# Weight staging buffer loaded in two halves per block, with one DMA semaphore per slot and half

A Trainium2 kernel in raw Bass, reviewed for correctness before it was run.

## The reference

~~~python
import jax, jax.numpy as jnp
from jax import lax
import numpy as np
D_MODEL = 1024
BATCH = 1
SEQ = 256
DEPTH = 2
DEC_BATCH = 8
DEC_SEQ = 4
PAST_LEN = 2048
PAGE_SIZE = 128
N_MEM = 256
D_CONV = D_MODEL // 2
CONV_K = 3
LRU_WIDTH = D_MODEL // 2
LRU_BLOCKS = 8
LRU_BLOCK = LRU_WIDTH // LRU_BLOCKS
LRU_CONV_K = 4
LRU_C = 8.0
ATT_HEADS = 4
ATT_HEAD_DIM = 128
ATT_WIDTH = ATT_HEADS * ATT_HEAD_DIM
N_BRANCH = 3
D_FF = 2816
IN_SPLITS = [D_CONV, D_CONV, D_CONV, LRU_WIDTH, LRU_WIDTH, ATT_WIDTH, N_BRANCH * D_MODEL]
IN_COLS = sum(IN_SPLITS)
IN_OFFSETS = [int(v) for v in np.cumsum(IN_SPLITS)[:-1]]
DN_ALPHA = (2.0 * DEPTH) ** 0.25
DN_BETA = (8.0 * DEPTH) ** -0.25
LN_EPS = 1e-5
kernel_name = "hybrid_conv_rglru_memattn_decoder_step"
def _layernorm(x, g, b):
    xf = x.astype(jnp.float32)
    mu = jnp.mean(xf, axis=-1, keepdims=True)
    var = jnp.mean(jnp.square(xf - mu), axis=-1, keepdims=True)
    y = (xf - mu) * lax.rsqrt(var + LN_EPS) * g.astype(jnp.float32) + b.astype(jnp.float32)
    return y.astype(x.dtype)
def _swiglu(x, wg, wu, wd):
    return (jax.nn.silu(x @ wg) * (x @ wu)) @ wd
def _causal_dwconv(u, buf, w):
    k = w.shape[0]
    t = u.shape[1]
    ext = jnp.concatenate([buf.astype(u.dtype), u], axis=1)
    y = ext[:, 0:t] * w[0]
    for j in range(1, k):
        y = y + ext[:, j:j + t] * w[j]
    return y, ext[:, t:]
def _block_diag(x, w):
    xs = x.reshape(x.shape[:-1] + (LRU_BLOCKS, LRU_BLOCK))
    return jnp.einsum('btnk,nkj->btnj', xs, w).reshape(x.shape)
def _lin_combine(c1, c2):
    a1, b1 = c1
    a2, b2 = c2
    return a1 * a2, a2 * b1 + b2
def _rg_lru(xc, h0, wa, ba, wx, bx, lam):
    r = jax.nn.sigmoid((_block_diag(xc, wa) + ba).astype(jnp.float32))
    i = jax.nn.sigmoid((_block_diag(xc, wx) + bx).astype(jnp.float32))
    log_a = -LRU_C * r * jax.nn.softplus(-lam.astype(jnp.float32))
    a = jnp.exp(log_a)
    b = jnp.sqrt(-jnp.expm1(2.0 * log_a)) * (i * xc.astype(jnp.float32))
    a_cum, b_cum = lax.associative_scan(_lin_combine, (a, b), axis=1)
    h = a_cum * h0.astype(jnp.float32)[:, None, :] + b_cum
    return h.astype(xc.dtype), h[:, -1].astype(h0.dtype)
def _mixer(x, k_mem, v_mem, conv_buf, lru_buf, h0, w_in, conv_w, conv_out,
           lru_conv_w, lru_conv_b, lru_wa, lru_ba, lru_wx, lru_bx, lru_lambda,
           lru_out, att_out, w_o):
    bsz, t, _ = x.shape
    z = x @ w_in
    cv, cb, cc, lx, lg, q, gl = jnp.split(z, IN_OFFSETS, axis=-1)
    u, new_conv = _causal_dwconv(cc * cv, conv_buf, conv_w)
    y_conv = (cb * u) @ conv_out
    xc, new_lru_buf = _causal_dwconv(lx, lru_buf, lru_conv_w)
    xc = xc + lru_conv_b
    h, h_last = _rg_lru(xc, h0, lru_wa, lru_ba, lru_wx, lru_bx, lru_lambda)
    y_lru = (h * jax.nn.gelu(lg)) @ lru_out
    qh = q.reshape(bsz, t, ATT_HEADS, ATT_HEAD_DIM)
    s = jnp.einsum('bthd,bmhd->bhtm', qh, k_mem).astype(jnp.float32) * (ATT_HEAD_DIM ** -0.5)
    p = jax.nn.softmax(s, axis=-1).astype(x.dtype)
    o = jnp.einsum('bhtm,bmhd->bthd', p, v_mem).reshape(bsz, t, ATT_WIDTH)
    y_att = o @ att_out
    g = jax.nn.sigmoid(gl).reshape(bsz, t, N_BRANCH, D_MODEL)
    merged = g[:, :, 0] * y_conv + g[:, :, 1] * y_lru + g[:, :, 2] * y_att
    return merged @ w_o, new_conv, new_lru_buf, h_last
def _layer(x, k_mem, v_mem, conv_buf, lru_buf, h0, W):
    (ln1_g, ln1_b, ln2_g, ln2_b, ln3_g, ln3_b,
     ffn1_wg, ffn1_wu, ffn1_wd, ffn2_wg, ffn2_wu, ffn2_wd,
     w_in, conv_w, conv_out, lru_conv_w, lru_conv_b, lru_wa, lru_ba, lru_wx, lru_bx,
     lru_lambda, lru_out, att_out, w_o) = W
    x = _layernorm(DN_ALPHA * x + 0.5 * _swiglu(x, ffn1_wg, ffn1_wu, ffn1_wd), ln1_g, ln1_b)
    m, new_conv, new_lru_buf, h_last = _mixer(
        x, k_mem, v_mem, conv_buf, lru_buf, h0, w_in, conv_w, conv_out,
        lru_conv_w, lru_conv_b, lru_wa, lru_ba, lru_wx, lru_bx, lru_lambda,
        lru_out, att_out, w_o)
    x = _layernorm(DN_ALPHA * x + m, ln2_g, ln2_b)
    x = _layernorm(DN_ALPHA * x + 0.5 * _swiglu(x, ffn2_wg, ffn2_wu, ffn2_wd), ln3_g, ln3_b)
    return x, new_conv, new_lru_buf, h_last
def setup_inputs(seed: int = 0) -> dict:
    key = jax.random.key(seed)
    ks = jax.random.split(key, 40)
    f32 = jnp.float32
    nrm = lambda k, shape, s: jax.random.normal(k, shape, f32) * s
    d = DEPTH
    u = jax.random.uniform(ks[0], (d, LRU_WIDTH), f32, 0.9, 0.999)
    a0 = u ** (1.0 / LRU_C)
    lru_lambda = jnp.log(a0) - jnp.log1p(-a0)
    return {
        "x_prompt": nrm(ks[1], (BATCH, SEQ, D_MODEL), 1.0),
        "x_sample": nrm(ks[2], (DEC_BATCH, DEC_SEQ, D_MODEL), 1.0),
        "cache_mem_k": nrm(ks[3], (d, DEC_BATCH, N_MEM, ATT_HEADS, ATT_HEAD_DIM), 1.0),
        "cache_mem_v": nrm(ks[4], (d, DEC_BATCH, N_MEM, ATT_HEADS, ATT_HEAD_DIM), DN_BETA),
        "state_conv": nrm(ks[5], (d, DEC_BATCH, CONV_K - 1, D_CONV), 1.0),
        "state_lru_conv": nrm(ks[6], (d, DEC_BATCH, LRU_CONV_K - 1, LRU_WIDTH), 1.0),
        "state_lru_h": nrm(ks[7], (d, DEC_BATCH, LRU_WIDTH), 0.5),
        "mem_prompt": nrm(ks[8], (BATCH, N_MEM, D_MODEL), 1.0),
        "ln1_g": 1.0 + nrm(ks[9], (d, D_MODEL), 0.02),
        "ln1_b": nrm(ks[10], (d, D_MODEL), 0.02),
        "ln2_g": 1.0 + nrm(ks[11], (d, D_MODEL), 0.02),
        "ln2_b": nrm(ks[12], (d, D_MODEL), 0.02),
        "ln3_g": 1.0 + nrm(ks[13], (d, D_MODEL), 0.02),
        "ln3_b": nrm(ks[14], (d, D_MODEL), 0.02),
        "ffn1_wg": nrm(ks[15], (d, D_MODEL, D_FF), D_MODEL ** -0.5),
        "ffn1_wu": nrm(ks[16], (d, D_MODEL, D_FF), D_MODEL ** -0.5),
        "ffn1_wd": nrm(ks[17], (d, D_FF, D_MODEL), DN_BETA * D_FF ** -0.5),
        "ffn2_wg": nrm(ks[18], (d, D_MODEL, D_FF), D_MODEL ** -0.5),
        "ffn2_wu": nrm(ks[19], (d, D_MODEL, D_FF), D_MODEL ** -0.5),
        "ffn2_wd": nrm(ks[20], (d, D_FF, D_MODEL), DN_BETA * D_FF ** -0.5),
        "w_in": nrm(ks[21], (d, D_MODEL, IN_COLS), D_MODEL ** -0.5),
        "conv_w": nrm(ks[22], (d, CONV_K, D_CONV), CONV_K ** -0.5),
        "conv_out": nrm(ks[23], (d, D_CONV, D_MODEL), DN_BETA * D_CONV ** -0.5),
        "lru_conv_w": nrm(ks[24], (d, LRU_CONV_K, LRU_WIDTH), LRU_CONV_K ** -0.5),
        "lru_conv_b": nrm(ks[25], (d, LRU_WIDTH), 0.02),
        "lru_wa": nrm(ks[26], (d, LRU_BLOCKS, LRU_BLOCK, LRU_BLOCK), LRU_BLOCK ** -0.5),
        "lru_ba": nrm(ks[27], (d, LRU_WIDTH), 0.02),
        "lru_wx": nrm(ks[28], (d, LRU_BLOCKS, LRU_BLOCK, LRU_BLOCK), LRU_BLOCK ** -0.5),
        "lru_bx": nrm(ks[29], (d, LRU_WIDTH), 0.02),
        "lru_lambda": lru_lambda,
        "lru_out": nrm(ks[30], (d, LRU_WIDTH, D_MODEL), DN_BETA * LRU_WIDTH ** -0.5),
        "w_k_mem": nrm(ks[31], (d, D_MODEL, ATT_WIDTH), D_MODEL ** -0.5),
        "w_v_mem": nrm(ks[32], (d, D_MODEL, ATT_WIDTH), DN_BETA * D_MODEL ** -0.5),
        "att_out": nrm(ks[33], (d, ATT_WIDTH, D_MODEL), DN_BETA * ATT_WIDTH ** -0.5),
        "w_o": nrm(ks[34], (d, D_MODEL, D_MODEL), DN_BETA * D_MODEL ** -0.5),
    }
def reference(x_prompt, x_sample, cache_mem_k, cache_mem_v, state_conv, state_lru_conv,
              state_lru_h, mem_prompt, ln1_g, ln1_b, ln2_g, ln2_b, ln3_g, ln3_b,
              ffn1_wg, ffn1_wu, ffn1_wd, ffn2_wg, ffn2_wu, ffn2_wd, w_in, conv_w,
              conv_out, lru_conv_w, lru_conv_b, lru_wa, lru_ba, lru_wx, lru_bx,
              lru_lambda, lru_out, w_k_mem, w_v_mem, att_out, w_o):
    dt = x_prompt.dtype
    bp = x_prompt.shape[0]
    weights = (ln1_g, ln1_b, ln2_g, ln2_b, ln3_g, ln3_b,
               ffn1_wg, ffn1_wu, ffn1_wd, ffn2_wg, ffn2_wu, ffn2_wd,
               w_in, conv_w, conv_out, lru_conv_w, lru_conv_b, lru_wa, lru_ba, lru_wx, lru_bx,
               lru_lambda, lru_out, att_out, w_o)
    xp = x_prompt
    xs = x_sample
    p_k, p_v, p_conv, p_lconv, p_h = [], [], [], [], []
    s_conv, s_lconv, s_h = [], [], []
    for l in range(DEPTH):
        W = tuple(w[l] for w in weights)
        k_mem = (mem_prompt @ w_k_mem[l]).reshape(bp, N_MEM, ATT_HEADS, ATT_HEAD_DIM)
        v_mem = (mem_prompt @ w_v_mem[l]).reshape(bp, N_MEM, ATT_HEADS, ATT_HEAD_DIM)
        conv0 = jnp.zeros((bp, CONV_K - 1, D_CONV), dt)
        lconv0 = jnp.zeros((bp, LRU_CONV_K - 1, LRU_WIDTH), dt)
        h0 = jnp.zeros((bp, LRU_WIDTH), dt)
        xp, nc, nl, nh = _layer(xp, k_mem, v_mem, conv0, lconv0, h0, W)
        p_k.append(k_mem)
        p_v.append(v_mem)
        p_conv.append(nc)
        p_lconv.append(nl)
        p_h.append(nh)
        xs, sc, sl, sh = _layer(xs, cache_mem_k[l], cache_mem_v[l], state_conv[l],
                                state_lru_conv[l], state_lru_h[l], W)
        s_conv.append(sc)
        s_lconv.append(sl)
        s_h.append(sh)
    return (xp, xs,
            jnp.stack(p_k), jnp.stack(p_v), jnp.stack(p_conv), jnp.stack(p_lconv), jnp.stack(p_h),
            jnp.stack(s_conv), jnp.stack(s_lconv), jnp.stack(s_h))
_drawn_inputs = setup_inputs
def setup_inputs(seed=0):
    import zlib
    import numpy as np
    out = dict(_drawn_inputs(seed))
    spreads = {}
    factors = {'cache_mem_k': 8.0, 'cache_mem_v': 8.0, 'lru_ba': 8.0, 'lru_bx': 7.072, 'att_out': 3.443}
    for name, (base, spread) in spreads.items():
        noise = np.random.default_rng([zlib.crc32(name.encode()), seed]).standard_normal(out[name].shape)
        drawn = base * np.exp(spread * noise) if base else spread * noise
        out[name] = __import__('jax').numpy.asarray(drawn.astype(out[name].dtype))
    for name, factor in factors.items():
        out[name] = (out[name] * factor).astype(out[name].dtype)
    return out
~~~

## The kernel before

This version passed the check below.

Parts that the change does not touch are left out, as marked.

~~~python
from contextlib import ExitStack
import concourse.bass as bass
from concourse import mybir
F32 = mybir.dt.float32
F32R = mybir.dt.float32r
ALU = mybir.AluOpType
ACT = mybir.ActivationFunctionType
AX_X = mybir.AxisListType.X
P = 128
HEAD = 128
BC = 256
GELU_C = 0.7978845608028654
GELU_A = 0.044715
ATANH_TERMS = 9
PITCH, SHIFT = 352, 24
WARM_NARROW, WARM_WIDE = 8, 8
ENDS_ON_ACT = 5
ROW_NAMES = ("ln1_g", "ln1_b", "ln2_g", "ln2_b", "ln3_g", "ln3_b", "conv_w", "lru_conv_w", "lru_conv_b",
             "lru_ba", "lru_bx", "lru_lambda")
FILLS = (((("k", 0, 0), ("k", 0, 1), ("v", 0, 0), ("v", 0, 1)), (("k", 1, 0),), (("k", 1, 1),)),
         ((("v", 1, 0), ("v", 1, 1)), (), ()))
def halves(K):
    cut = 4 if K > 4 else 2
    return ((0, cut), (cut, K))
class Plan:
    def __init__(self, L, KF, KB):
# ... lines 27 to 29 left out
        for l in range(L):
            at = {}
            gaps = {"F1": before, "Z": FILLS[l][0], "F2": FILLS[l][1]}
            for name, sizes in (("F1", [8] * KF), ("D1", down * 4), ("Z", [8] * 12), ("B", [8, KB] * 12),
                                ("O", [8] * 4), ("F2", [8] * KF), ("D2", down * 4)):
                fills = gaps.get(name, ())
                if name in gaps and (l, name) != (0, "F1"):
                    self.fills.append([(len(self.size) + 1 + 2 * i, f) for i, f in enumerate(fills)])
                at[name] = len(self.size) + len(fills)
                self.size += [8] * len(fills) + list(sizes)
# ... lines 40 to 42 left out
        self.fills.append([])
        for k, (n, (kind, l, _)) in enumerate(fill for gap in self.fills for fill in gap):
            self.done[l, kind] = k + 1
            self.index[n] = k
    def fills_done(self, l, kind):
        return self.done[l, kind]
    def old_half(self, n, h):
        cut = halves(self.size[n - 2])[0][1]
        return int(halves(self.size[n])[h][1] > cut)
class Order:
    def __init__(self, eng, sem):
# ... lines 54 to 62 left out
def hybrid_decoder_step(nc, I, O, dims):
    L, NS, TS, TP, M, D, FF, CK, LK, AH = dims
    T = TP + NS * TS
    DC = LW = D // 2
    KD = D // P
    KB = DC // P
    KF = FF // P
    NT = TP // P
    MT = M // P
    assert LW == DC == AH * HEAD and TP == M == BC and KF % 2 == 0 and KD == 8 and KB == 4 and L == len(FILLS)
    ALPHA = (2.0 * L) ** 0.25
    EPS = 1e-5
    SCALE = HEAD ** -0.5
    CG, LG_ = CK - 1 + TS, LK - 1 + TS
    CX, LX = CK - 1 + TP + NS * CG, LK - 1 + TP + NS * LG_
    CO, LO = CX - (CK - 1), LX - (LK - 1)
    CS, LS = TP + CK - 1, TP + LK - 1
    DK = (8, 8, KF - 16)
    PAIRS_F, PAIRS_D = KF // 2, KD // 2
    plan = Plan(L, KF, KB)
    NB = len(plan.size)
    ROWS, r = {}, 0
    for name, n in zip(ROW_NAMES, (KD,) * 6 + (CK * KB, LK * KB, KB, KB, KB, KB)):
        ROWS[name] = r
        r += n
    NPR = r
    NSC, NSL = NS * (CK - 1), NS * (LK - 1)
    NST = NSC + NSL + NS
    C_PC, C_PL, C_PH = 0, CK - 1, CK - 1 + LK - 1
    C_SC = C_PH + 1
    C_SL = C_SC + NSC
    C_SH = C_SL + NSL
    NCOL = C_SH + NS
    with ExitStack() as ctx:
        def sb(name, shape, dt=F32):
            return ctx.enter_context(nc.sbuf_tensor(name, shape, dt))
        def sem(name):
            return ctx.enter_context(nc.semaphore(name))
        raw = sb("raw", [P, 2, 8, BC])
        whi = sb("whi", [P, 2, 8, T], F32R)[:, :, :, 0:BC]
        wlo = sb("wlo", [P, 2, 8, T], F32R)[:, :, :, 0:BC]
# ... lines 104 to 124 left out
        KV, BATCH = AH * M, NS // 2
        kv_more = sb("kv_more", [P, 2, KV])
        POOL_WORDS = 2 * KB * LX + 2 * KB * T + KB * T * 2 + KB * CX + 2 * KB * LX
        pool = sb("pool", [P, POOL_WORDS])
        def view(at, *dims):
            n = 1
            for d in dims:
                n *= d
            v = pool[:, at:at + n]
            assert at + n <= POOL_WORDS
            if len(dims) == 2:
                v = v.rearrange("p (a b) -> p a b", a=dims[0])
            elif len(dims) == 3:
                v = v.rearrange("p (a b c) -> p a b c", a=dims[0], b=dims[1])
            return v
        o = 0
        lxe = view(o, KB, LX); o += KB * LX
        o_xc = o
        xc = view(o, KB, LX); o += KB * LX
        lgb = view(o, KB, T); o += KB * T
        q = view(o, KB, T); o += KB * T
        o_cv = o
        cv = view(o, KB, T); o += KB * T
        cb = view(o, KB, T); o += KB * T
        cve = view(o, KB, CX); o += KB * CX
        o_t2 = o
        t2 = view(o, KB, LX); o += KB * LX
        t3 = view(o, KB, LX); o += KB * LX
        tg = view(o_xc, 2, T)
        t1 = lxe
        u = y[:, :, :].rearrange("p k t -> p (k t)")[:, 0:KB * CX].rearrange("p (k t) -> p k t", k=KB)
        kv = [kv_more[:, e, :] for e in range(2)] + [view(o_cv + e * KV, KV) for e in range(2)]
        assert BATCH == 4 and 2 * KV <= 2 * KB * T + KB * CX and KV == MT * AH * HEAD
        kv_k = [t.rearrange("p (h m) -> p h m", h=AH) for t in kv]
        kv_v = [t.rearrange("p (t c) -> p t c", t=MT) for t in kv]
        a = o_t2
        pr = view(a, NT, M); a += NT * M
        prt = view(a, MT, TP); a += MT * TP
        spr = view(a, M); a += M
        sov = view(a, P); a += P
        assert a <= o_t2 + 2 * KB * LX
        GROUP = NS * TS
        SPREAD = NS * AH * GROUP
        assert GROUP == 32 and 2 * KV + SPREAD <= 2 * KB * T + KB * CX and SPREAD <= KB * LX and SPREAD <= KB * T
        qz_flat = view(o_cv + 2 * KV, SPREAD)
        pz_flat = [view(0, SPREAD), view(2 * KB * LX, SPREAD)]
        qz = qz_flat.rearrange("p (b h c) -> p b h c", b=NS, h=AH)
        pz = [t.rearrange("p (b h c) -> p b h c", b=NS, h=AH) for t in pz_flat]
        a = 0
        th = view(a, 2, T); a += 2 * T
        sg = view(a, 2, T); a += 2 * T
        hf = view(a, 2, T); a += 2 * T
        sums = view(a, 2, 2, T); a += 4 * T
        sq = view(a, 2, T); a += 2 * T
        mean = view(a, T); a += T
        msq = view(a, T); a += T
        var = view(a, T); a += T
        lnv = view(a, T); a += T
        rstd = view(a, T); a += T
        mem = view(a, KD, M); a += KD * M
        raw_first = view(a, 2, T + 2); a += 2 * (T + 2)
        memh, meml = hh[:, 0:KD, 0:M], hl[:, 0:KD, 0:M]
        ps = ctx.enter_context(nc.psum_tensor("ps", [P, 8, 512], F32))
        raw_full = [sem("raw_full0"), sem("raw_full1")]
        first_in = [sem("first_in0"), sem("first_in1"), sem("first_in2")]
        second_in = sem("second_in")
        first_hi, first_lo = sem("first_hi"), sem("first_lo")
        warm_ready = sem("warm_ready")
        hi_ready, lo_ready, pe_half, drained = sem("hi_ready"), sem("lo_ready"), sem("pe_half"), sem("drained")
        x_in = [sem("x_in0"), sem("x_in1"), sem("x_in2"), sem("x_in3")]
        mem_in, pts_in, sts_in, bd_in = sem("mem_in"), sem("pts_in"), sem("sts_in"), sem("bd_in")
        consts, bd_zero = sem("consts"), sem("bd_zero")
        mem_hi, mem_lo = sem("mem_hi"), sem("mem_lo")
        x_full, xh_ready, x_ready = sem("x_full"), sem("xh_ready"), sem("x_ready")
        k_out, v_out, col_out, y_out = sem("k_out"), sem("v_out"), sem("col_out"), sem("y_out")
        der_exp, der_abs = sem("der_exp"), sem("der_abs")
        ffn_tanh, ffn_hi, h_ready = sem("ffn_tanh"), sem("ffn_hi"), sem("h_ready")
        summed, sq_ready, stats_psum = sem("summed"), sem("sq_ready"), sem("stats_psum")
        mean_ready, msq_ready, var_ready, rstd_ready = sem("mean_ready"), sem("msq_ready"), sem("var_ready"), sem("rstd_ready")
        centred, normed, y_last = sem("centred"), sem("normed"), sem("y_last")
        fill_out = sem("fill_out")
        gy_hi, gy_ready, scaled_first, first_ready = (
            sem("gy_hi"), sem("gy_ready"), sem("scaled_first"), sem("first_ready"))
        tile_done, y_tail = sem("tile_done"), sem("y_tail")
        dve_order = sem("dve_order")
        a_full, a_hi, conv_done = sem("a_full"), sem("a_hi"), sem("conv_done")
        xc_ready, bd_psum, bd_tanh = sem("xc_ready"), sem("bd_psum"), sem("bd_tanh")
        g_sq, g_in, g_tanh, lru_t, lru_sqrt, lru_d = sem("g_sq"), sem("g_in"), sem("g_tanh"), sem("lru_t"), sem("lru_sqrt"), sem("lru_d")
        b_full, b_hi, b_ready = sem("b_full"), sem("b_hi"), sem("b_ready")
        gate_tanh, added, m_hi, m_ready = sem("gate_tanh"), sem("added"), sem("m_hi"), sem("m_ready")
        col_ready = sem("col_ready")
        kv_in = [sem("kv_in0"), sem("kv_in1"), sem("kv_in2"), sem("kv_in3")]
        kv_used = sem("kv_used")
        qz_zero, qz_ready, s_negmax, s_exp, s_prob, spt_psum, pz_zero, pz_ready, sov_ready, so_psum = (
            sem("qz_zero"), sem("qz_ready"), sem("s_negmax"), sem("s_exp"), sem("s_prob"), sem("spt_psum"),
            sem("pz_zero"), sem("pz_ready"), sem("sov_ready"), sem("so_psum"))
        sc_psum, p_negmax, p_exp, p_prob, prt_psum, prt_ready = (
            sem("sc_psum"), sem("p_negmax"), sem("p_exp"), sem("p_prob"), sem("prt_psum"), sem("prt_ready"))
        pv_psum, c_hi, c_ready = sem("pv_psum"), sem("c_hi"), sem("c_ready")
        block = ctx.enter_context(nc.Block())
        def samples(v, start, width, lo, hi):
            return v[:, :, start:start + NS * width].rearrange("p k (b w) -> p k b w", w=width)[:, :, :, lo:hi]
        def own_columns(v):
            step = AH * GROUP + TS
            return bass.AP(v.tensor, v.offset, [v.ap[0], [step, NS], [GROUP, AH], [1, TS]])
        def tokens(v):
            return v[:, :, TP:T].rearrange("p k (b w) -> p k b w", w=TS)
        def fill_source(f):
            kind, l, c = f
            return I["w_k_mem" if kind == "k" else "w_v_mem"][l, c]
        def gap(q):
            return plan.fills[q]
        def gains(l, ln):
            r = ROWS[f"ln{ln + 1}_g"]
            return pts[:, l, r:r + 2 * KD].rearrange("p (c k) -> p k c", c=2)
        splits = [q for q in range(3 * L) if gap(q)]
        def third(n, q):
            return n + (4 if gap(q) else 3)
        def z_number(l, j):
            fills = len(gap(3 * l))
            return plan.at[l]["Z"] - fills + j + min(j, fills)
        def z_blocks(l):
            fills = gap(3 * l)
            for j in range(12):
                yield z_number(l, j), j, None
                if j < len(fills):
                    yield fills[j][0], None, fills[j][1]
        @block.sync
        def _(sp):
            def load(n, s, src):
                sp.wait_ge(lo_ready, 2 * n - 2)
                sp.dma_start(raw[:, s, 0:src.shape[1], :], src).then_inc(raw_full[s], 16)
            def fills(gap):
                for n, f in gap:
                    load(n, n % 2, fill_source(f))
            for l in range(L):
                at = plan.at[l]
                def ffn(k, f0, d0, gap):
                    if l == 0 and k == 1:
                        src = I["ffn1_wg"][0, 0]
                        for c, full in enumerate((*first_in, raw_full[0])):
                            sp.dma_start(raw[:, 0, 2 * c:2 * c + 2, :], src[:, 2 * c:2 * c + 2, :]).then_inc(full, 16)
                        src = I["ffn1_wu"][0, 0]
                        for (k0, k1), full in zip(halves(KD), (second_in, raw_full[1])):
                            sp.dma_start(raw[:, 1, k0:k1, :], src[:, k0:k1, :]).then_inc(full, 16)
                    else:
                        n = f0 - len(gap)
                        load(n, n % 2, I[f"ffn{k}_wg"][l, 0])
                        fills(gap)
                        load(f0 + 1, (f0 + 1) % 2, I[f"ffn{k}_wu"][l, 0])
                    with sp.Fori(1, PAIRS_F) as i:
                        for s, w in enumerate((f"ffn{k}_wg", f"ffn{k}_wu")):
                            load(f0 + 2 * i + s, (f0 + s) % 2,
                                 I[w][l, bass.ds(i, 1)].rearrange("o p k n -> p (o k) n"))
                    for b in range(3 * PAIRS_D):
                        j, c = divmod(b, 3)
                        load(d0 + b, (d0 + b) % 2, I[f"ffn{k}_wd"][l, j][:, 8 * c:8 * c + DK[c], :])
                ffn(1, at["F1"], at["D1"], gap(3 * l - 1) if l else ())
                for n, j, f in z_blocks(l):
                    load(n, n % 2, I["w_in"][l, j] if f is None else fill_source(f))
                for b, w in enumerate(("conv_out", "lru_out", "att_out")):
                    for i in range(PAIRS_D):
                        n = at["B"] + 8 * b + 2 * i
                        load(n, n % 2, I["w_in"][l, 12 + 4 * b + i])
                        load(n + 1, (n + 1) % 2, I[w][l, i])
                for j in range(PAIRS_D):
                    load(at["O"] + j, (at["O"] + j) % 2, I["w_o"][l, j])
                ffn(2, at["F2"], at["D2"], gap(3 * l + 1))
            for p in range(PAIRS_D - 1):
                sp.wait_ge(x_full, KD * (3 * L - 1) + min(2 * p + 2, ENDS_ON_ACT))
                if 2 * p + 2 > ENDS_ON_ACT:
                    sp.wait_ge(y_last, 2 * p + 2 - ENDS_ON_ACT)
                sp.dma_start(O["y"][:, 2 * p:2 * p + 2, :], x[:, 2 * p:2 * p + 2, :]).then_inc(y_out, 16)
            sp.wait_ge(k_out, 16 * L)
            sp.wait_ge(v_out, 16 * L)
            sp.wait_ge(col_out, 16 * L)
            sp.wait_ge(y_out, 16 * PAIRS_D)
        @block.gpsimd
        def _(pool_e):
            g = nc.gpsimd
            g.memset(ident[:, :], 0.0).then_inc(consts, 1)
            pool_e.wait_ge(consts, 1)
            g.affine_select(out=ident[:, :], in_=ident[:, :], compare_op=ALU.not_equal, fill=1.0, base=0,
                            pattern=[[-1, P]], channel_multiplier=1).then_inc(consts, 1)
            g.memset(ones[:, :], 1.0 / D).then_inc(consts, 1)
            for i, c in enumerate((4.0, 2.0, 4.0)):
                g.memset(eps[:, i:i + 1], EPS * c * c).then_inc(consts, 1)
            g.memset(junk[:, :], 1.0).then_inc(consts, 1)
            g.memset(bd[:, :, :, :], 0.0).then_inc(bd_zero, 1)
            pool_e.wait_ge(bd_zero, 1)
            pool_e.wait_ge(x_ready, KD)
            g.dma_start(pts[:, :, :], I["params"]).then_inc(pts_in, 16)
            pool_e.wait_ge(h_ready, 3)
            g.dma_start(sts[:, :, :, :], I["states"]).then_inc(sts_in, 16)
            g.dma_start(mem[:, :, :], I["mem"]).then_inc(mem_in, 16)
            for l in range(L):
                if l > 0:
                    pool_e.wait_ge(bd_psum, l * 8)
                for j, w in enumerate(("lru_wa", "lru_wx")):
                    for e in range(2):
                        h = P // 2
                        g.dma_start(bd[e * h:(e + 1) * h, j, :, e * h:(e + 1) * h],
                                    I[w][l].rearrange("(k e) a b -> e a k b", e=2)[e]).then_inc(bd_in, 16)
                pool_e.wait_ge(fill_out, plan.fills_done(l, "k"))
                g.dma_start(O["p_mem_k"][l], kt[:, :, :]).then_inc(k_out, 16)
                pool_e.wait_ge(fill_out, plan.fills_done(l, "v"))
                g.dma_start(O["p_mem_v"][l], vt[:, :, :]).then_inc(v_out, 16)
                for b in range(2 * NS):
                    if b == 2:
                        pool_e.wait_ge(conv_done, l + 1)
                    if b >= BATCH:
                        pool_e.wait_ge(kv_used, l * (2 * NS) + b - BATCH + 1)
# ... lines 337 to 350 left out
        def _(pe):
# ... lines 352 to 360 left out
            def stream(n, s, K, operand, bank, start=True, stop=True, ready=None):
                for h, (k0, k1) in enumerate(halves(K)):
                    pe.wait_ge(lo_ready, 2 * n + h + 1)
                    for k in range(k0, k1):
                        if ready is not None:
                            ready(k)
# ... lines 367 to 372 left out
            def first_blocks(n):
                for s, k in ((s, k) for s in range(2) for k in range(KD)):
# ... lines 375 to 378 left out
                    if s == 0 and k % 2 == 0:
                        pe.wait_ge(lo_ready if k % 4 else first_lo, k // 4 + 1)
                    for h, (k0, _) in enumerate(halves(KD)):
                        if s == 1 and k == k0:
                            pe.wait_ge(lo_ready, 2 * (n + s) + h + 1)
                    for t in range(2):
                        out = ps[:, 2 * s + t, 0:T]
# ... lines 386 to 395 left out
            def early_block(n, q, blocks, behind_first):
                s = n % 2
                pe.wait_ge(drained, n - blocks)
                for h, (k0, k1) in enumerate(halves(KD)):
                    pe.wait_ge(lo_ready, 2 * n + h + 1)
                    for k in range(k0, k1):
                        pe.wait_ge(gy_ready, (KD + 1) * q + k + 2)
                        for t in range(2):
# ... lines 404 to 415 left out
            def fill(n, f):
                s, bank = n % 2, 6
                pe.wait_ge(fill_out, plan.index[n])
                for h, (k0, k1) in enumerate(halves(KD)):
                    pe.wait_ge(lo_ready, 2 * n + h + 1)
                    for k in range(k0, k1):
                        for t in range(2):
                            out, c = ps[:, bank + t, 0:BC], slice(t * P, (t + 1) * P)
# ... lines 424 to 430 left out
            def last_block(n, K, operand, bank, start, l, ln, blocks):
                q, s, fills = 3 * l + ln, n % 2, gap(3 * l + ln)
                def stat(kind, tile, first=False, last=False):
                    return mm(ps[:, 4 + kind, 0:T], ones[:, :], tile, start=first, stop=last)
                cut = halves(K)[0][1]
                for t in range(2):
                    for k in range(K):
                        if t == 0 and k in (0, cut):
                            pe.wait_ge(lo_ready, 2 * n + (k > 0) + 1)
                        if t == 1 and k == K - 1:
                            for kind in range(2):
# ... lines 442 to 463 left out
            for l in range(L):
                at = plan.at[l]
                def ffn(f, f0, d0, ln):
                    def pair(i):
                        for s in range(2):
                            n = f0 + 2 * i + s
                            pe.wait_ge(drained, n - 1)
                            stream(n, (f0 + s) % 2, KD, x_tiles, 2 * s)
                    if l + f == 0:
                        first_blocks(f0)
                    else:
                        first_of_x(f0 + 1, 3 * l + 2 * f - 1)
                    with pe.Fori(0, PAIRS_F // 2) as i:
                        pair(2 * i + 1)
# ... lines 478 to 489 left out
                def lru_gates(r):
                    pe.wait_ge(xc_ready, l * KB + 2 * r + 2)
                    pe.wait_ge(bd_in, (l + 1) * 64)
                    pe.wait_ge(fill_out, plan.fills_done(0, "v") if l == 0 else plan.fills_done(1, "v"))
                    if r:
                        pe.wait_ge(bd_tanh, l * 8 + 4)
# ... lines 496 to 499 left out
                Z, B = at["Z"], at["B"]
# ... lines 501 to 560 left out
                    gate(0, i)
                    if i % 2:
                        for b in range(BATCH):
                            sample_scores(i // 2 * BATCH + b)
                    if i == PAIRS_D - 1:
                        prompt_scores(0)
                    if i == 0:
                        pe.wait_ge(conv_done, l + 1)
                    project(0, i)
                for i in range(PAIRS_D):
                    if i > 0:
                        pe.wait_ge(p_exp, l * (NT * AH) + NT * i)
                        prompt_scores(i)
                    gate(1, i)
                    if i == 0:
                        pe.wait_ge(s_prob, l + 1)
                        for m in range(MT):
                            r = nc.tensor.transpose(ps[:, 7, m * P:(m + 1) * P], spr[:, m * P:(m + 1) * P], ident[:, :])
                        r.then_inc(spt_psum, 1)
                    prompt_transposes(i)
                    if i == 0:
                        pe.wait_ge(b_ready, l + 1)
                    project(1, i)
                    if i == 0:
                        pe.wait_ge(pz_ready, MT * (l + 1))
                    prompt_values(i)
                    if i % 2:
                        for b in range(BATCH):
                            sample_values(i // 2 * BATCH + b)
                def sample_outputs(k):
                    if k == KD // 2:
                        pe.wait_ge(sov_ready, l + 1)
                        nc.tensor.transpose(ps[:, 6, HEAD:HEAD + P], sov[:, :], ident[:, :]).then_inc(so_psum, 1)
                for i in range(PAIRS_D):
                    gate(2, i, sample_outputs if i == 0 else None)
                    if i == 0:
                        pe.wait_ge(c_ready, (l + 1) * (AH + 1))
                    project(2, i)
                pe.wait_ge(gate_tanh, (l + 1) * (3 * PAIRS_D))
                for j in range(PAIRS_D):
                    n = at["O"] + j
                    if j > 0:
                        pe.wait_ge(drained, n - 1)
                    if j == 0:
                        stream(n, n % 2, KD, h_tiles(3 * KB), 0,
                               ready=lambda k: pe.wait_ge(m_ready, l * PAIRS_D + k // 2 + 1) if k % 2 == 0 else None)
                    elif j < PAIRS_D - 1:
                        stream(n, n % 2, KD, h_tiles(3 * KB), 2 * (j % 2))
                    else:
                        last_block(n, KD, h_tiles(3 * KB), 2 * (j % 2), True, l, 1, 1)
                ffn(1, at["F2"], at["D2"], 2)
        @block.scalar
        def _(act):
            s_ = nc.scalar
            def split(n, s, k0, k1):
                s_.copy(whi[:, s, k0:k1, :], raw[:, s, k0:k1, :]).then_inc(hi_ready, 1)
            def hi(n, h):
                k0, k1 = halves(plan.size[n])[h]
                if h == 0:
                    act.wait_ge(raw_full[n % 2], 16 * (n // 2 + 1))
                act.wait_ge(pe_half, 2 * (n - 2) + 1 + plan.old_half(n, h))
                split(n, n % 2, k0, k1)
            for c in range(PAIRS_D):
                s_.dma_start(x[:, 2 * c:2 * c + 2, :], I["x"][:, 2 * c:2 * c + 2, :]).then_inc(x_in[c], 16)
            for c in range(PAIRS_D):
                p = slice(2 * c, 2 * c + 2)
                act.wait_ge((*first_in, raw_full[0])[c], 16)
                s_.copy(whi[:, 0, p, :], raw[:, 0, p, :]).then_inc(hi_ready if c % 2 else first_hi, 1)
                act.wait_ge(x_in[c], 16)
                s_.copy(xh[:, p, :], x[:, p, :]).then_inc(xh_ready, 2)
            for (k0, k1), full in zip(halves(KD), (second_in, raw_full[1])):
                act.wait_ge(full, 16)
                split(1, 1, k0, k1)
            def load_ln():
                s_.activation(junk[:, 1:2], junk[:, 0:1], ACT.Ln)
            act.wait_ge(consts, 7)
            for l in range(L):
                at = plan.at[l]
                def ffn(f, f0, d0, ln):
                    q, s = 3 * l + ln, f0 % 2
                    def pair(i, first_of_stage):
                        n = f0 + 2 * i
                        def hi_next(e, h):
                            k0, k1 = halves(KD)[h]
                            if h == 0:
                                act.wait_ge(raw_full[(s + e) % 2], 16 * ((f0 + 2 + e) // 2 + 1) + 16 * i)
                            act.wait_ge(pe_half, 2 * (n + e) + 1 + h)
                            split(n + 2 + e, (s + e) % 2, k0, k1)
                        def gate_tanh_():
                            s_.activation(th[:, :, :], ps[:, 0:2, 0:T], ACT.Tanh, scale=0.5).then_inc(ffn_tanh, 1)
                        if first_of_stage:
                            act.wait_ge(first_ready, 2 * (q - ln + (0 if f == 0 else 2)))
                            s_.activation(th[:, :, :], sg[:, :, :], ACT.Tanh, scale=0.5).then_inc(ffn_tanh, 1)
                            hi_next(1, 0)
                            hi_next(1, 1)
                            write_x(*divmod(3 * l + 2 * f - 1, 3), 0)
                        else:
                            hi_next(0, 0)
                            act.wait_ge(pe_half, 2 * n + 2)
                            gate_tanh_()
                            hi_next(0, 1)
                            hi_next(1, 0)
                            hi_next(1, 1)
                        act.wait_ge(drained, n + 2)
                        s_.copy(hh[:, bass.ds(i * 2, 2), :], hf[:, :, :]).then_inc(ffn_hi, 1)
                        if first_of_stage:
                            write_x(*divmod(3 * l + 2 * f - 1, 3), 1)
                    start = 0
                    if l + f > 0:
                        pair(0, True)
                        start = 1
                    with act.Fori(start, PAIRS_F) as i:
                        pair(i, False)
                    load_ln()
                    for b in range(3 * PAIRS_D - 1):
                        j, c = divmod(b, 3)
                        n = d0 + b
                        if b == 3 * PAIRS_D - 2 and q in splits:
                            memory_hi(q, 2 * (n - 1) + 2)
                        for h in range(2):
                            if n + 2 < NB:
                                hi(n + 2, h)
                        if c == 2:
                            squares(n, j, l, ln)
                    norm(n + 1, l, ln)
                def memory_hi(q, used):
                    act.wait_ge(mem_in, 16 if q == 0 else 32)
                    act.wait_ge(pe_half, used)
                    for h in range(2):
                        c = slice(4 * h, 4 * h + 4)
                        s_.copy(memh[:, c, :], mem[:, c, :]).then_inc(mem_hi, 1)
                def squares(n, j, l, ln):
                    q = 3 * l + ln
                    act.wait_ge(drained, n + 1)
                    out = sums[:, 1] if j == 0 else sq[:, :, :]
                    s_.activation(out, y[:, 2 * j:2 * j + 2, :], ACT.Square).then_inc(sq_ready, 1)
                    if q < 3 * L - 1:
                        if j == 0:
                            s_.copy(xh_wide[:, :, T:T + 2], gains(l, ln)).then_inc(gy_hi, 1)
                        for k in (2 * j, 2 * j + 1):
                            gained(l, ln, k)
                def gained(l, ln, k):
                    g = ROWS[f"ln{ln + 1}_g"] + k
                    s_.activation(xh[:, k, :], y[:, k, :], ACT.Copy, scale=pts[:, l, g:g + 1]).then_inc(gy_hi, 1)
# ... lines 705 to 776 left out
                Z, B = at["Z"], at["B"]
# ... lines 778 to 796 left out
                def lru_tanh(r):
                    for k in range(2):
                        for j, t in enumerate((t1, t2)):
                            act.wait_ge(bd_psum, l * 8 + 4 * r + 2 * k + j + 1)
                            s_.activation(t[:, 2 * r + k, 0:LO], ps[:, 4 + 2 * k + j, 0:LO], ACT.Tanh, scale=0.5,
# ... lines 802 to 876 left out
        def _(dve):
            v = nc.vector
            sub, add, mult = ALU.subtract, ALU.add, ALU.mult
            od = Order(dve, dve_order)
            def rest(out, full, high):
                return v.tensor_tensor(out, full, high.bitcast(F32), sub)
            def split(n, s, h, k0, k1):
                dve.wait_ge(hi_ready, 2 * n + h + 1)
                rest(wlo[:, s, k0:k1, :], raw[:, s, k0:k1, :], whi[:, s, k0:k1, :]).then_inc(lo_ready, 1)
            def lo(n, h):
                k0, k1 = halves(plan.size[n])[h]
                split(n, n % 2, h, k0, k1)
            dve.wait_ge(bd_zero, 1)
            v.tensor_copy(hh[:, KF - 1, 0:BC], bd[:, 0, 0:2, :].rearrange("p k c -> p (k c)")).then_inc(warm_ready, 1)
            for c in range(PAIRS_D):
                p = slice(2 * c, 2 * c + 2)
                dve.wait_ge(hi_ready if c % 2 else first_hi, c // 2 + 1)
                rest(wlo[:, 0, p, :], raw[:, 0, p, :], whi[:, 0, p, :]).then_inc(lo_ready if c % 2 else first_lo, 1)
                dve.wait_ge(x_in[c], 16)
                dve.wait_ge(xh_ready, 2 * c + 2)
# ... lines 897 to 899 left out
            for l in range(L):
                at = plan.at[l]
                def gate_constants():
                    dve.wait_ge(pts_in, 16)
                    for j, name in enumerate(("lru_ba", "lru_bx")):
                        od.did(v.tensor_scalar(der[:, j, :], pts[:, l, ROWS[name]:ROWS[name] + KB], 0.5, None, mult))
                    dve.wait_ge(der_exp, l + 1)
# ... lines 907 to 926 left out
                    od.did(v.scalar_tensor_tensor(der[:, 2, :], acc, 4.0, der[:, 3, :], mult, add))
                def ffn(f, f0, d0, ln):
                    q, s = 3 * l + ln, f0 % 2
                    done = l * (2 * PAIRS_F) + f * PAIRS_F
                    def pair(i, first_of_stage):
                        n = f0 + 2 * i
                        def lo_next(e, h):
                            split(n + 2 + e, (s + e) % 2, h, *halves(KD)[h])
                        if first_of_stage:
                            lo_next(0, 1)
# ... lines 937 to 950 left out
                        dve.wait_ge(ffn_hi, done + i + 1)
                        rest(hl[:, bass.ds(i * 2, 2), :], hf[:, :, :], hh[:, bass.ds(i * 2, 2), :]).then_inc(h_ready, 1)
                    start = 0
                    if l + f > 0:
# ... lines 955 to 1017 left out
                def norm(n, scale, blocks, l, ln):
# ... lines 1019 to 1021 left out
                    v.scalar_tensor_tensor(y[:, KD - 2, :], x[:, KD - 2, :], scale, ps[:, bank, 0:T],
                                           mult, add).then_inc(y_tail, 1)
                    for kind, tile in enumerate((y[:, KD - 2, :], sq[:, 0, :])):
                        if kind == 0:
                            dve.wait_ge(y_tail, q + 1)
# ... lines 1027 to 1098 left out
                Z, B, O_ = at["Z"], at["B"], at["O"]
# ... lines 1100 to 1318 left out
def kernel(**inputs):
# ... lines 1320 to 1324 left out
    L, D, FF = a["ffn1_wg"].shape
    _, TP, _ = a["x_prompt"].shape
    NS, TS, _ = a["x_sample"].shape
    M = a["mem_prompt"].shape[1]
    CK, DC = a["conv_w"].shape[1:]
    LK = a["lru_conv_w"].shape[1]
    AH, HD = a["cache_mem_k"].shape[3:]
    KD, KB, T = D // P, DC // P, TP + NS * TS
    def cut(w, first, cols):
        w = w[:, :, first:first + cols]
        return w.reshape(L, w.shape[1] // P, P, cols // BC, BC).transpose(0, 3, 2, 1, 4)
    arrays = {}
    for name in ("ffn1_wg", "ffn1_wu", "ffn1_wd", "ffn2_wg", "ffn2_wu", "ffn2_wd", "w_in", "conv_out", "lru_out",
                 "att_out", "w_o", "w_k_mem", "w_v_mem"):
        arrays[name] = cut(a[name], 0, a[name].shape[2])
    x = _np.concatenate([a["x_prompt"][0], a["x_sample"].reshape(NS * TS, D)], axis=0)
    arrays["x"] = x.T.reshape(KD, P, T).transpose(1, 0, 2)
# ... lines 1342 to 1351 left out
    NSC, NSL = NS * (CK - 1), NS * (LK - 1)
# ... lines 1353 to 1356 left out
    for name, value in arrays.items():
        value = _np.ascontiguousarray(value)
        feeds[f"in_{name}"] = value
        I[name] = nc.dram_tensor(f"in_{name}", value.shape, _mybir.dt.from_np(value.dtype), kind="ExternalInput").ap()
    for name, shape in outs.items():
        O[name] = nc.dram_tensor(f"out_{name}", shape, _mybir.dt.float32, kind="ExternalOutput").ap()
# ... lines 1363 to 1368 left out
    edges = _np.cumsum((0,) + sizes)
    pc, pl, ph, sc, sl, sh = (cols[:, e0:e1] for e0, e1 in zip(edges, edges[1:]))
    result = (y[:TP].reshape(1, TP, D), y[TP:].reshape(NS, TS, D), k, v,
              pc.reshape(L, 1, CK - 1, DC), pl.reshape(L, 1, LK - 1, DC), ph.reshape(L, 1, DC),
# ... lines 1373 to 1375 left out
~~~

## The change

The change splits each weight block's DMA into the two halves that the ScalarE and VectorE splits already use. Each half of a staging slot is refilled as soon as the bytes it overwrites have been consumed, instead of after the whole old block. Four semaphores, `raw_full[s][h]`, replace two, so ScalarE can start on a half when that half has landed. The startup loads of blocks 0 and 1 signal only the second-half semaphores, and the wait formulas carry that offset as `n // 2 + h`.

~~~diff
--- before.py
+++ after.py
@@ -184,9 +184,9 @@
         mem = view(a, KD, M); a += KD * M
         raw_first = view(a, 2, T + 2); a += 2 * (T + 2)
         memh, meml = hh[:, 0:KD, 0:M], hl[:, 0:KD, 0:M]
         ps = ctx.enter_context(nc.psum_tensor("ps", [P, 8, 512], F32))
-        raw_full = [sem("raw_full0"), sem("raw_full1")]
+        raw_full = [[sem(f"raw_full{s}{h}") for h in range(2)] for s in range(2)]
         first_in = [sem("first_in0"), sem("first_in1"), sem("first_in2")]
         second_in = sem("second_in")
         first_hi, first_lo = sem("first_hi"), sem("first_lo")
         warm_ready = sem("warm_ready")
@@ -250,33 +250,38 @@
                 if j < len(fills):
                     yield fills[j][0], None, fills[j][1]
         @block.sync
         def _(sp):
+            def load_half(n, s, h, src, old):
+                k0, k1 = halves(src.shape[1])[h]
+                sp.wait_ge(lo_ready, 2 * (n - 2) + 1 + old)
+                sp.dma_start(raw[:, s, k0:k1, :], src[:, k0:k1, :]).then_inc(raw_full[s][h], 16)
             def load(n, s, src):
-                sp.wait_ge(lo_ready, 2 * n - 2)
-                sp.dma_start(raw[:, s, 0:src.shape[1], :], src).then_inc(raw_full[s], 16)
+                for h in range(2):
+                    load_half(n, s, h, src, plan.old_half(n, h))
             def fills(gap):
                 for n, f in gap:
                     load(n, n % 2, fill_source(f))
             for l in range(L):
                 at = plan.at[l]
                 def ffn(k, f0, d0, gap):
                     if l == 0 and k == 1:
                         src = I["ffn1_wg"][0, 0]
-                        for c, full in enumerate((*first_in, raw_full[0])):
+                        for c, full in enumerate((*first_in, raw_full[0][1])):
                             sp.dma_start(raw[:, 0, 2 * c:2 * c + 2, :], src[:, 2 * c:2 * c + 2, :]).then_inc(full, 16)
                         src = I["ffn1_wu"][0, 0]
-                        for (k0, k1), full in zip(halves(KD), (second_in, raw_full[1])):
+                        for (k0, k1), full in zip(halves(KD), (second_in, raw_full[1][1])):
                             sp.dma_start(raw[:, 1, k0:k1, :], src[:, k0:k1, :]).then_inc(full, 16)
                     else:
                         n = f0 - len(gap)
                         load(n, n % 2, I[f"ffn{k}_wg"][l, 0])
                         fills(gap)
                         load(f0 + 1, (f0 + 1) % 2, I[f"ffn{k}_wu"][l, 0])
                     with sp.Fori(1, PAIRS_F) as i:
                         for s, w in enumerate((f"ffn{k}_wg", f"ffn{k}_wu")):
-                            load(f0 + 2 * i + s, (f0 + s) % 2,
-                                 I[w][l, bass.ds(i, 1)].rearrange("o p k n -> p (o k) n"))
+                            src = I[w][l, bass.ds(i, 1)].rearrange("o p k n -> p (o k) n")
+                            for h in range(2):
+                                load_half(f0 + 2 * i + s, (f0 + s) % 2, h, src, h)
                     for b in range(3 * PAIRS_D):
                         j, c = divmod(b, 3)
                         load(d0 + b, (d0 + b) % 2, I[f"ffn{k}_wd"][l, j][:, 8 * c:8 * c + DK[c], :])
                 ffn(1, at["F1"], at["D1"], gap(3 * l - 1) if l else ())
@@ -615,21 +620,20 @@
             def split(n, s, k0, k1):
                 s_.copy(whi[:, s, k0:k1, :], raw[:, s, k0:k1, :]).then_inc(hi_ready, 1)
             def hi(n, h):
                 k0, k1 = halves(plan.size[n])[h]
-                if h == 0:
-                    act.wait_ge(raw_full[n % 2], 16 * (n // 2 + 1))
+                act.wait_ge(raw_full[n % 2][h], 16 * (n // 2 + h))
                 act.wait_ge(pe_half, 2 * (n - 2) + 1 + plan.old_half(n, h))
                 split(n, n % 2, k0, k1)
             for c in range(PAIRS_D):
                 s_.dma_start(x[:, 2 * c:2 * c + 2, :], I["x"][:, 2 * c:2 * c + 2, :]).then_inc(x_in[c], 16)
             for c in range(PAIRS_D):
                 p = slice(2 * c, 2 * c + 2)
-                act.wait_ge((*first_in, raw_full[0])[c], 16)
+                act.wait_ge((*first_in, raw_full[0][1])[c], 16)
                 s_.copy(whi[:, 0, p, :], raw[:, 0, p, :]).then_inc(hi_ready if c % 2 else first_hi, 1)
                 act.wait_ge(x_in[c], 16)
                 s_.copy(xh[:, p, :], x[:, p, :]).then_inc(xh_ready, 2)
-            for (k0, k1), full in zip(halves(KD), (second_in, raw_full[1])):
+            for (k0, k1), full in zip(halves(KD), (second_in, raw_full[1][1])):
                 act.wait_ge(full, 16)
                 split(1, 1, k0, k1)
             def load_ln():
                 s_.activation(junk[:, 1:2], junk[:, 0:1], ACT.Ln)
@@ -641,10 +645,9 @@
                     def pair(i, first_of_stage):
                         n = f0 + 2 * i
                         def hi_next(e, h):
                             k0, k1 = halves(KD)[h]
-                            if h == 0:
-                                act.wait_ge(raw_full[(s + e) % 2], 16 * ((f0 + 2 + e) // 2 + 1) + 16 * i)
+                            act.wait_ge(raw_full[(s + e) % 2][h], 16 * ((f0 + 2 + e) // 2 + h) + 16 * i)
                             act.wait_ge(pe_half, 2 * (n + e) + 1 + h)
                             split(n + 2 + e, (s + e) % 2, k0, k1)
                         def gate_tanh_():
                             s_.activation(th[:, :, :], ps[:, 0:2, 0:T], ACT.Tanh, scale=0.5).then_inc(ffn_tanh, 1)
~~~

## The check

The check is the build for the chip, then a run in the instruction-level simulator with its race detector on. The run must end, and the outputs must be finite and agree with the reference within bounds. The ways it can end:

A. it passes
B. a data race: two accesses to the same memory (SBUF, PSUM or DRAM) that nothing orders, a PSUM bank conflict among them
C. a semaphore race: a wait that different increments can meet, or an increment or clear that is not ordered with a wait and can change what the wait sees
D. deadlock or hang: instructions wait on each other for ever, whether the build finds the cycle, the simulator stops, or the run times out
E. NaN or inf turns up in an output or on the way
F. wrong values: finite, but they differ from the reference by more than the check allows
G. a read of memory that was never written or still holds another tile's data, or an access out of bounds
H. the build refuses the kernel: no space, an operand or instruction that the hardware rules do not allow, or a check of the builder such as low-precision accumulation
I. the chip stops the program with an error

## The review, before the run

**Counts on `raw_full`.** Block 0 increments only `raw_full[0][1]`, and block 1 only `raw_full[1][1]`. Every later block adds 16 to both halves of its slot. After block n, half 0 stands at 16·(n//2) and half 1 at 16·(n//2+1), which is `16 * (n // 2 + h)`. In `hi_next`, block f0+2i+2+e gives `(f0 + 2 + e) // 2 + h` plus i, the same number. For block 2 the waits are 16 and 32. Safe.

**Data in `raw`.** `load_half` waits for `lo_ready >= 2 * (n - 2) + 1 + old`. VectorE's `rest` for a half follows ScalarE's copy of it through `hi_ready`, so this wait covers both readers.
- 8 after 8, and 8 or 6 mixed: the cut is 4, so old equals h. Safe.
- 8 after 4: the cut is 2, so both halves get old = 1. Safe.
- 4 after 4: old is 0, then 1. Safe.
- 4 after 8: half 0 is rows 0:2 and half 1 is rows 2:4. Neither passes the old cut of 4, so both get old = 0. The bytes are right, because rows 0:4 were the old half 0.

In the Fori, `old = h` is right because block n-2 is always an 8-row block there. Block 2's first half waits for `lo_ready >= 1`. That leans on VectorE order for the chunk signalled through `first_lo`, as the old wait did.

**Increments in flight on one semaphore.** This place deserves the least trust. Half 0 of block n always waits until half 0 of block n-2 was consumed, so `raw_full[s][0]` has one DMA in flight. `raw_full[s][1]` has that property only where half 1 gets old = 1. The 4-after-8 case breaks it: byte overlap decides the wait, but the semaphore belongs to the half index.

It occurs at the step from Z to B in each layer. In layer 0, F1 takes 22 blocks and D1 12, then Z with four fills takes 16, so B = 50. Block 51 has size 4 and block 49 size 8, both in slot 1. Both halves of block 51 wait for `lo_ready >= 99`, which is VectorE's first half of block 49.

That proves only that `raw_full[1][0]` was met for block 49. Its second-half DMA may still be in flight, and ScalarE may not have passed `hi(49, 1)`, which waits for `raw_full[1][1] >= 400`. The count before block 49 is 384. Both DMA 49/1 and DMA 51/1 add 16, so either one, or a mixture, can meet 400. DMA 51/1 is also half the size.

The intervening loads of block 50 wait for at most `lo_ready >= 98`, so they add no order. Issuing both from SP does not order their completion either. The Trainium skill's "DMA: Bandwidth & Descriptors" page says completion is not FIFO per issuing engine, and that two in-flight DMAs sharing a semaphore can satisfy a wait early. The startup code keeps separate semaphores for its concurrent loads for the same reason. The old `lo_ready >= 2 * n - 2` had closed this case.

One escape would be an order in the omitted Z code that puts `hi(49, 1)` before VectorE's `lo(49, 0)`. The visible helpers give none: `lo` waits only for `hi_ready >= 2 * n + h + 1`.

**Deadlock.** Every new SP wait is no later than the old one, and the values rise in program order. Safe.

**Build.** About a hundred semaphores are used against the 256 on the core, of which some are reserved. `src.shape[1]` agrees with the plan's sizes 8, 6 and 4. Slicing the dynamic source after `rearrange` only adds a static offset. Any use of `raw_full` in omitted lines would have needed editing.

**Numerics and coverage.** The arithmetic is unchanged and the two halves cover every row. If the simulator's DMAs land in issue order the values stay right, so a failure would come from the detector.

Chances: A 0.18, B 0.07, C 0.67, D 0.02, E 0.01, F 0.02, G 0.01, H 0.02, I 0.00.

Forecast: C

## The result

The version failed with a semaphore race.

~~~text
SemaphoreRace: SP (I-218) increments semaphore 103:raw_full11 from 400 to 416 and is not ordered after Activation (I-9416)'s wait for it >= 400, which can be met by SP (I-210) (incremented it to 400) and also by this update: on hardware the wait may pass after either.
~~~

## The repair

A later version passed the same check. Against the failing version:

~~~diff
--- before.py
+++ after.py
@@ -251,19 +251,19 @@
                     yield fills[j][0], None, fills[j][1]
         @block.sync
         def _(sp):
             def load_half(n, s, h, src, old):
                 k0, k1 = halves(src.shape[1])[h]
                 sp.wait_ge(lo_ready, 2 * (n - 2) + 1 + old)
                 sp.dma_start(raw[:, s, k0:k1, :], src[:, k0:k1, :]).then_inc(raw_full[s][h], 16)
             def load(n, s, src):
                 for h in range(2):
-                    load_half(n, s, h, src, plan.old_half(n, h))
+                    load_half(n, s, h, src, max(h, plan.old_half(n, h)))
             def fills(gap):
                 for n, f in gap:
                     load(n, n % 2, fill_source(f))
             for l in range(L):
                 at = plan.at[l]
                 def ffn(k, f0, d0, gap):
                     if l == 0 and k == 1:
                         src = I["ffn1_wg"][0, 0]
                         for c, full in enumerate((*first_in, raw_full[0][1])):
~~~

## Why

**Cause.** The new `load` passes `plan.old_half(n, h)` to `load_half`, which waits for `lo_ready >= 2 * (n - 2) + 1 + old` and then increments `raw_full[s][h]`. `old_half` answers a question about rows: which half of block n-2 held the bytes that this half overwrites. The semaphore, however, is chosen by h. `old` falls below h only where a 4-row block follows an 8-row block in one slot. There half 1 covers rows 2:4, which lie inside the old half 0 (rows 0:4), so `old` is 0 although h is 1.

**Arithmetic.** In layer 0, F1 has 22 blocks and D1 12. Z with its four fills has 16, so B starts at block 50. Block 49 has 8 rows, block 51 has 4, and both use slot 1.

- ScalarE's `hi(49, 1)` waits for `raw_full[1][1]` at 16·(24 + 1) = 400.
- The second-half load of block 49 raises that semaphore from 384 to 400.
- The second-half load of block 51 raises it from 400 to 416. It waits only for `lo_ready >= 99`, VectorE's first half of block 49.

Reaching 99 proves that block 49's first half was copied by ScalarE and finished by VectorE. It says nothing about ScalarE's wait for the second half, which comes later. Both loads add 16 to a count of 384, so either can bring it to 400. This is the tool's statement: SP (I-218) "increments semaphore 103:raw_full11 from 400 to 416 and is not ordered after" the wait for 400.

The numbers fit. If each wait and each DMA takes one number, I-210 is the DMA of half 1 of block 49. The waits and DMAs of both halves of block 50 and both halves of block 51 follow, eight instructions in all, ending at I-218.

**Repair.** The only changed line passes `max(h, plan.old_half(n, h))`. For half 1 of block 51 the wait becomes `lo_ready >= 100`. VectorE reaches 100 only after `hi_ready >= 100`, which is ScalarE's copy of the second half of block 49. ScalarE makes that copy after its wait for 400. The increment to 416 is therefore ordered behind the wait, and the first load has landed before the second is issued.

This cures the fault rather than silencing the check. Each of the four semaphores now has at most one load in flight. Keeping `old_half` inside the `max` is needed for an 8-row block after a 4-row one, where half 0 overwrites both old halves and needs `old` = 1.

The change alters a wait only where h is 1 and `old_half` is 0, which is the first 4-row block of B in each layer. The `Fori` loads already pass h. The startup loads, the offset in `n // 2 + h` and the ScalarE waits are not part of the repair and stay as they were.

**Not settled.** The message reports one place. Layer 1 has the same block sizes at its step from Z to B, so it should have the same race, but no run above shows it. Nor does any run show wrong values.

## On a chip

It could do harm. The Trainium skill's page "DMA: Bandwidth & Descriptors" says that loads from one issuing engine need not finish in order, and that two DMAs in flight on one semaphore can satisfy a wait early. By the code, ScalarE could then copy rows 4:8 of slot 1 before block 49's weights have landed, giving silently wrong values if the timing falls that way; no chip run is shown.

## The review in hindsight

The review was right, down to the semaphore, the block pair and the value 400; it did not write 416, but its 384 plus two increments of 16 gives it. The deciding step was to separate two questions: "byte overlap decides the wait, but the semaphore belongs to the half index." It had just found that the 4-after-8 case gives the right bytes, and it did not stop there. It went on to ask how many loads can be in flight on `raw_full[s][1]`, put block numbers in, and saw that `lo_ready >= 99` proves only block 49's first half. It also checked that block 50's loads add no order, since they wait for at most 98, and that `lo(49, 0)` does not imply `hi(49, 1)`. The run bears all of this out, and no real flaw shows.

## What to carry to other kernels

When one load is split into parts with a semaphore for each part, check two conditions for every issue: that the overwritten bytes are free, and that the previous wait on the same semaphore has been passed, or the load that it counts has landed, before this one is issued. A wait computed from byte overlap is sure to give only the first. Test it at the places where block sizes change, because there the part that frees the bytes and the part that owns the semaphore can differ. Loads from one issuing engine may complete out of order, so program order on the issuer does not fill the gap.
